# A change to a kernel

A Trainium2 kernel in raw Bass. Each change is traced through the code before it is run; then its result is given, and at the end why.

## The inputs

From the reference program:

~~~python
D_MODEL = 1024
BATCH = 1
SEQ = 512
DEPTH = 1
SSM_HEADS = 16
SSM_HEAD_DIM = 64
SSM_WIDTH = SSM_HEADS * SSM_HEAD_DIM
SSM_GROUPS = 2
SSM_STATE = 128
CONV_WIDTH = 4
CHUNK = 128
CONV_DIM = SSM_WIDTH + 2 * SSM_GROUPS * SSM_STATE
ATT_HEADS = 16
ATT_HEAD_DIM = 64
ATT_WIDTH = ATT_HEADS * ATT_HEAD_DIM
Q_BLOCK = 128
MIX_WIDTH = SSM_WIDTH + ATT_WIDTH
D_FF = 4 * D_MODEL
SPLITS = [SSM_WIDTH,
          SSM_WIDTH + CONV_DIM,
          SSM_WIDTH + CONV_DIM + SSM_HEADS,
          SSM_WIDTH + CONV_DIM + SSM_HEADS + ATT_WIDTH,
          SSM_WIDTH + CONV_DIM + SSM_HEADS + 2 * ATT_WIDTH,
          SSM_WIDTH + CONV_DIM + SSM_HEADS + 3 * ATT_WIDTH]
IN_COLS = SPLITS[-1] + ATT_HEADS
DEEPNORM_ALPHA = (2.0 * DEPTH) ** 0.25
DEEPNORM_BETA = (8.0 * DEPTH) ** -0.25
LN_EPS = 1e-5
RMS_EPS = 1e-5
HEAD_DIM = 64
N_Q_HEADS = 8
N_KV_HEADS = 2
Q_REP = N_Q_HEADS // N_KV_HEADS
ATTN_WIDTH = N_Q_HEADS * HEAD_DIM
KV_WIDTH = N_KV_HEADS * HEAD_DIM
WINDOW = 128
def setup_inputs(seed=0):
    out = dict(first_inputs(seed))
    for name, value in second_inputs(seed + 1).items():
        if name != "x":
            out[name + "_2"] = value
    return out
def setup_inputs(seed=0):
    import zlib
    import numpy as np
    out = dict(_drawn_inputs(seed))
    spreads = {}
    factors = {'conv_b': 6.241,
     'ln1_b': 2.981,
     'ln2_b': 3.117,
     'b_in_2': 3.012,
     'sinks_2': 50.595,
     'ln_v_g_2': 5.92,
     'ln_v_b_2': 25.869,
     'b_spatial_2': 4.199,
     'b_router_2': 3.664,
     'b_gate_2': 8.0,
     'b_up_2': 8.0,
     'b_down_2': 6.376,
     'ln2_b_2': 2.851,
     'b_out_2': 2.905}
    for name, (base, spread) in spreads.items():
        noise = np.random.default_rng([zlib.crc32(name.encode()), seed]).standard_normal(out[name].shape)
        drawn = base * np.exp(spread * noise) if base else spread * noise
        out[name] = __import__('jax').numpy.asarray(drawn.astype(out[name].dtype))
    for name, factor in factors.items():
        out[name] = (out[name] * factor).astype(out[name].dtype)
    return out
~~~

## The kernel

This version passes the check below. Parts that the changes do not touch are left out, as marked.

~~~python
from contextlib import ExitStack
import concourse.bass as bass
from concourse import mybir
F32 = mybir.dt.float32
BF16 = mybir.dt.bfloat16
I32 = mybir.dt.int32
U32 = mybir.dt.uint32
ALU = mybir.AluOpType
ACT = mybir.ActivationFunctionType
AX_X = mybir.AxisListType.X
P = 128
D = 1024
S = 512
T = S // P
KB = D // P
HALF = 512
# ... lines 17 to 30 left out
EXPERTS = 32
# ... lines 32 to 36 left out
CAP = 64
MAX_SLOTS = S * TOP_K // CAP + EXPERTS - 1
LIST = MAX_SLOTS + 1
MOST = S // CAP
SLOT = 4096
RING = 4
# ... lines 43 to 77 left out
class Weights:
# ... lines 79 to 91 left out
    def view(self, key):
# ... lines 93 to 95 left out
        at = (n % RING) * SLOT
# ... lines 97 to 102 left out
    def load(self, sp, keys):
        for key in keys:
# ... lines 105 to 112 left out
            at = (n % RING) * SLOT
# ... lines 114 to 123 left out
    def step(ins):
        count[0] += 1
        ins.then_inc(sem, 1)
        eng.wait_ge(sem, count[0])
    return step
def bc_mid(ap, n):
    return ap.unsqueeze(1).to_broadcast([ap.shape[0], n, ap.shape[-1]])
def bc_last(ap, n):
    return ap.unsqueeze(2).to_broadcast([ap.shape[0], ap.shape[-1], n])
# ... lines 133 to 137 left out
        def sb(name, shape, dt=F32):
            return ctx.enter_context(nc.sbuf_tensor(name, shape, dt))
        sem = G.sem
# ... lines 141 to 152 left out
        ps = G.ps
# ... lines 154 to 283 left out
def stage_streams(nc, A, G):
    with ExitStack() as ctx:
        def sb(name, shape, dt=F32):
            return ctx.enter_context(nc.sbuf_tensor(name, shape, dt))
        sem = G.sem
        ps = G.ps
# ... lines 290 to 300 left out
        rows = sb("sum_rows", [48, S])
# ... lines 302 to 381 left out
        def _(pe):
# ... lines 383 to 410 left out
            def sums():
# ... lines 412 to 415 left out
                for t in range(T):
                    at = slice(t * P, (t + 1) * P)
# ... lines 418 to 523 left out
def stage_mixer(nc, A, G):
# ... lines 525 to 528 left out
    with ExitStack() as ctx:
        def sb(name, shape, dt=F32):
            return ctx.enter_context(nc.sbuf_tensor(name, shape, dt))
        sem = G.sem
        ps = G.ps
# ... lines 534 to 653 left out
        def _(pe):
# ... lines 655 to 708 left out
            def ssm_in(n):
                c, g = n // 2, n % 2
                at = slice(c * P, (c + 1) * P)
# ... lines 712 to 778 left out
        def _(dve):
# ... lines 780 to 829 left out
            def ssm_out(n):
                c, g = n // 2, n % 2
                at = slice(c * P, (c + 1) * P)
# ... lines 833 to 881 left out
        def sem(x):
            return G.sem(f"{name}_{x}")
        self.nc, self.G, self.gain, self.shift = nc, G, gain, shift
        self.u_ok, self.var_ok, self.root_ok = sem("u_ok"), sem("var_ok"), sem("root_ok")
        self.normed, self.step, self.gain_in = sem("normed"), sem("step"), sem("gain_in")
# ... lines 887 to 895 left out
        nc, X = self.nc, self.G.X
# ... lines 897 to 907 left out
        nc, X = self.nc, self.G.X
# ... lines 909 to 913 left out
        nc, X = self.nc, self.G.X
# ... lines 915 to 920 left out
def stage_out(nc, A, G):
    with ExitStack() as ctx:
        def sb(name, shape, dt=F32):
            return ctx.enter_context(nc.sbuf_tensor(name, shape, dt))
        sem = G.sem
        ps = G.ps
# ... lines 927 to 929 left out
        sq_ok, added, ss_done, ss_read, rt_ok, r_ok, scaled = (sem(x) for x in (
            "sq_ok", "sq_added", "ss_done", "ss_read", "rms_root", "rms_ok", "scaled"))
        a_done, y_done, ya_ok, y_read, x_in, turned, h_ok = (sem(x) for x in (
# ... lines 933 to 967 left out
        def _(pe):
            def half(t, banks, k0, done):
# ... lines 970 to 1008 left out
        def _(dve):
# ... lines 1010 to 1028 left out
            gate = G.gate[:, 0, :].rearrange("p (h n) -> p h n", h=2)
# ... lines 1030 to 1094 left out
def stage_ffn(nc, A, G):
    with ExitStack() as ctx:
        def sb(name, shape, dt=F32):
            return ctx.enter_context(nc.sbuf_tensor(name, shape, dt))
        sem = G.sem
        ps = G.ps
# ... lines 1101 to 1135 left out
        def _(sp):
            ln.load(sp)
            G.W.upto(sp, G.W.index[("q2",)] + RING)
            sp.wait_ge(G.y_zeroed, 16 * (-(-(LIST - EXPERTS) * CAP // P)))
# ... lines 1140 to 1143 left out
        def _(act):
# ... lines 1145 to 1148 left out
            for g in range(FG):
                for j in range(2):
                    act.wait_ge(seven.done, seven.product(2 * g, "P1", j))
                    nc.scalar.copy(result("C21", j), bank(2 * g, "P1", j)).then_inc(seven.p1_kept, 1)
                for name in seven.ORDER if g == 0 else ():
                    for j in range(2):
                        act.wait_ge(seven.done, seven.product(1, name, j))
                        nc.scalar.copy(kept(name)[:, j, :], bank(1, name, j)).then_inc(seven.kept_act, 1)
            def copy_x(t):
                act.wait_ge(turned, t + 1)
                for half in range(2 if t < T - 1 else 1):
                    nc.scalar.copy(G.hT[:, 4 * half:4 * half + 4, t * P:(t + 1) * P],
                                   ps[:, 2 * (t % 2) + half, :].rearrange("p (k n) -> p k n", n=P)).then_inc(h_ok, 1)
# ... lines 1162 to 1170 left out
        def _(pe):
            def landed(f):
                for h in range(2):
                    G.W.wait(pe, (("up", "down")[f % 2], f // 2, h))
            def operands_ready(f, name):
                g = f // 2
                if name in ("P1", "P2" if f % 2 else "P3"):
                    G.W.wait(pe, (("up", "down")[f % 2], g, 0 if name == "P1" else 1))
# ... lines 1179 to 1201 left out
            def seven_products(f):
                for name in seven.ORDER:
                    operands_ready(f, name)
                    x, y = x_operand(f, seven.X_OF[name]), y_operand(f, seven.Y_OF[name])
                    for j in range(2):
# ... lines 1207 to 1212 left out
                        else:
                            for b in range(2):
                                at = (2 * j + b) * P
# ... lines 1216 to 1253 left out
        def _(dve):
# ... lines 1255 to 1262 left out
            def up(g):
# ... lines 1264 to 1266 left out
                for h in range(2):
                    G.W.wait(dve, ("up", g, h))
# ... lines 1269 to 1298 left out
            def down(g):
                f = 2 * g + 1
                y = lambda name: y_operand(f, name)
                def keep(*names):
                    for name in names if g else ():
                        for j in range(2):
                            rows = kept(name)[:, j, :]
                            dve.wait_ge(seven.done, seven.product(f, name, j))
                            seven.wait_kept(dve, g - 1, name, j)
                            nc.vector.tensor_tensor(rows, rows, bank(f, name, j), ALU.add).then_inc(seven.kept_dve, 1)
# ... lines 1309 to 1337 left out
            dve.wait_ge(ln.gain_in, 32)
            for t in range(T):
                x, mv = G.X[:, t, :], ln.mv
                for h in range(2):
                    n = 2 * t + h
                    at = slice(h * HALF, (h + 1) * HALF)
                    add(n)
                    dve.wait_ge(dn_read, n + 1)
                    nc.vector.tensor_tensor(out_rows(t, h), out_rows(t, h), G.gate[:, 1, at], ALU.mult).then_inc(gated, 1)
# ... lines 1347 to 1352 left out
                nc.vector.tensor_scalar(mv[:, t, 2:3], mv[:, t, 1:2], EPS, None, ALU.add).then_inc(ln.var_ok, 1)
                nc.vector.scalar_tensor_tensor(out=x, in0=x, scalar=mv[:, t, 0:1], in1=ln.gb[:, 0, :], op0=ALU.subtract,
                                               op1=ALU.mult).then_inc(ln.normed, 1)
                dve.wait_ge(ln.root_ok, t + 1)
# ... lines 1357 to 1361 left out
            nc.vector.tensor_copy(G.hT[:, 4:8, (T - 1) * P:], ps[:, 3, :].rearrange("p (k n) -> p k n", n=P)).then_inc(h_ok, 1)
def stage_second(nc, A, G):
    NB = 2 * T
    with ExitStack() as ctx:
        def sb(name, shape, dt=F32):
            return ctx.enter_context(nc.sbuf_tensor(name, shape, dt))
        sem = G.sem
        ps = G.ps
# ... lines 1370 to 1383 left out
        bsp = sb("b_spatial_cols", [P, 8])
        tb = sb("token_bias", [P, 1152])
# ... lines 1386 to 1391 stand in the diff
        q = {x: sem("s2_" + x) for x in names}
        iota_i = sb("iota_int", [P, P], I32)
        tok_i = sb("token_int", [P, T], I32)
        place_i = sb("rank_of_place_int", [P, EXPERTS], I32)
# ... lines 1396 to 1398 left out
        def _(sp):
            w = [(sinks[:], A["sinks_2"][0:1, :].to_broadcast([P, Q_HEADS])),
# ... lines 1401 to 1403 left out
                 (lnr[:, 0, :], A["ln_v_g_2"][0:1, :].to_broadcast([P, HALF])),
                 (lnr[:, 1, :], A["ln_v_b_2"][0:1, :].to_broadcast([P, HALF])),
                 (b_out[:], A["b_out_2"][0:1, :].to_broadcast([P, D]))]
            for dst, src in w:
                sp.dma_start(dst, src).then_inc(q["params"], 16)
            ln.load(sp)
# ... lines 1410 to 1415 stand in the diff
                             G.X[:, t, :]).then_inc(G.h_out, 16)
        @block.gpsimd
        def _(pool):
            nc.gpsimd.iota(iota_i[:], pattern=[[1, P]], base=0, channel_multiplier=0).then_inc(q["iota_ok"], 1)
            nc.gpsimd.iota(tok_i[:], pattern=[[P, T]], base=0, channel_multiplier=1).then_inc(q["iota_ok"], 1)
            nc.gpsimd.iota(place_i[:, 0:FIXED], pattern=[[1, FIXED]], base=EXPERTS - FIXED, channel_multiplier=0)\
# ... lines 1422 to 1427 left out
            for n in range(NB):
# ... lines 1429 to 1433 left out
                if n == NB - 2:
                    pool.wait_ge(q["gn_mid"], 1)
                    for i, op in ((0, ALU.mult), (1, ALU.add)):
                        nc.gpsimd.tensor_tensor(g[:], g[:], bc_mid(lnr[:, i, :], T), op).then_inc(q["gn_ok"], 1)
                        pool.wait_ge(q["gn_ok"], i + 1)
        @block.scalar
        def _(act):
# ... lines 1441 to 1469 left out
            for b in range(2):
                act.wait_ge(q["sgT_done"], 2 * b + 2)
                nc.scalar.copy(mixT[:, 4 + 2 * b + 1, :], ps[:, 4 + 2 * b + 1, :]).then_inc(q["sgT_ok"], 1)
            def copy_x(t):
                act.wait_ge(q["turned"], t + 1)
                for half in range(2 if t < T - 1 else 1):
                    nc.scalar.copy(G.hT[:, 4 * half:4 * half + 4, t * P:(t + 1) * P],
                                   ps[:, 4 + half, :].rearrange("p (k n) -> p k n", n=P)).then_inc(q["h_ok"], 1)
            ln.root(act, 0)
            ln.root(act, 1)
            copy_x(0)
            ln.root(act, 2)
# ... lines 1482 to 1487 stand in the diff
            G.W.wait(pe, ("q2",))
            w = G.W.view(("q2",))
            for j in range(4):
                for k in range(KB):
                    for a in range(2):
                        m = nc.tensor.matmul(ps[HEAD * a:HEAD * a + HEAD, j, :], w[:, k, 256 * a + HEAD * j:256 * a + HEAD * (j + 1)],
                                             G.hT[:, k, :], start=(k == 0), stop=(k == KB - 1))
# ... lines 1495 to 1561 left out
            def spatial_turned():
# ... lines 1563 to 1565 left out
                nc.tensor.transpose(ps[:, 7, 0:8], bsp_rows[:], G.ident[0:8, 0:8]).then_inc(q["wt_done"], 1)
# ... lines 1567 to 1600 left out
            def out(t):
                if t >= 2:
                    pe.wait_ge(q["y_read"], t - 1)
# ... lines 1604 to 1629 left out
            pe.wait_ge(G.router_in, 32)
            router(0)
            turn_x(1)
# ... lines 1633 to 1638 stand in the diff
        @block.vector
        def _(dve):
            table = chain(dve, q["table_ok"])
            dve.wait_ge(q["iota_ok"], 3 + PERIOD)
            nc.vector.tensor_copy(G.place[:], place_i[0:EXPERTS, :])
            table(nc.vector.tensor_copy(G.iota[:], iota_i[:]))
# ... lines 1645 to 1687 left out
            def spatial_weights():
                dve.wait_ge(q["wt_done"], 1)
                for h in range(2):
                    nc.vector.tensor_tensor(wspT[:, 4 * h:4 * h + 4, :], ps[:, 4 + h, :].rearrange("p (g n) -> p g n", n=P),
                                            bc_mid(G.tri[:], 4), ALU.mult).then_inc(q["wt_ok"], 1)
# ... lines 1693 to 1704 left out
            def gate_scaled():
                dve.wait_ge(q["groot_ok"], 1)
                step(nc.vector.reciprocal(gs[:, 3, :], gs[:, 2, :]))
                nc.vector.tensor_tensor(g3, g3, bc_last(gs[:, 3, :], HEAD), ALU.mult).then_inc(q["gn_mid"], 1)
# ... lines 1709 to 1745 left out
            def finish(t):
# ... lines 1747 to 1749 left out
                nc.vector.tensor_tensor(x2, x2, ps[:, 2 * (t % 2):2 * (t % 2) + 2, :], ALU.add).then_inc(q["y_read"], 1)
                dve.wait_ge(q["y_read"], t + 1)
# ... lines 1752 to 1754 left out
                nc.vector.tensor_scalar(mv[:, t, 2:3], mv[:, t, 1:2], EPS, None, ALU.add).then_inc(ln.var_ok, 1)
                nc.vector.scalar_tensor_tensor(out=x, in0=x, scalar=mv[:, t, 0:1], in1=ln.gb[:, 0, :], op0=ALU.subtract,
                                               op1=ALU.mult).then_inc(ln.normed, 1)
                dve.wait_ge(ln.root_ok, t + 1)
# ... lines 1759 to 1773 left out
            dve.wait_ge(ln.gain_in, 32)
# ... lines 1775 to 1777 left out
            dve.wait_ge(G.router_in, 32)
# ... lines 1779 to 1786 left out
def stage_route(nc, A, G):
    TK = T * TOP_K
    E = EXPERTS
    ctx = G.stage
    def sb(name, shape, dt=F32):
        return ctx.enter_context(nc.sbuf_tensor(name, shape, dt))
    sem = G.sem
    ps = G.ps
    X = G.experts
    top, idx, neg = G.top, G.top_at, G.neg_top
    iota, rank, steps, tok, tok2, upper, place = G.iota, G.rank, G.steps, G.tok, G.tok2, G.upper, G.place
# ... lines 1798 to 1802 left out
    mem = sb("members", [P, T, E])
    cmpn = sb("count_steps", [P, E, MOST - 1])
# ... lines 1805 to 1812 left out
    slothot = sb("slot_token_gate", [P, TK, 2, LIST])
    G.late_tiles = [colhot[:, 4 * n:4 * n + 4, :].rearrange("p a s -> p (a s)") for n in range(4)]
    G.late_tiles += [slothot[:, 4 * n:4 * n + 4].rearrange("p a b s -> p (a b s)") for n in range(4)]
    nrow = sb("slots_row", [P, E])
    key = sb("order_key", [E, E])
# ... lines 1818 to 1824 stand in the diff
    Z = sb("slot_places", [E, LIST])
    upto = sb("upto_row", [P, 2, E])
    sef = sb("slot_expertf", [P, LIST])
    new = sb("slot_new", [P, LIST])
    names = "step exp_ok mem_ok cnt_done hot_ok hot_used list_done".split()
    q = {x: sem("rt_" + x) for x in names}
    share = sb("gate_matrix", [P, T, E])
# ... lines 1832 to 1836 left out
    place_ok, tab_ok, before_ok, Z_ok, hop, list_ok = (sem("rt_" + x) for x in (
        "place_ok", "tab_ok", "before_ok", "slot_places_ok", "hop", "list_ok"))
    G.list_ok, G.list_done = list_ok, q["list_done"]
    G.share_turned = share_turned = sem("rt_share_turned")
# ... lines 1841 to 1852 stand in the diff
        pool.wait_ge(first_ids_ok, 1)
        nc.gpsimd.indirect_dma_start(X.xg[:], None, G.h_dram[:, :], bass.IndirectOffsetOnAxis(X.ids[:, 0:1], 0))\
# ... lines 1855 to 1876 stand in the diff
        m.then_inc(first_listed, 1)
        one = G.ones[0:E, :]
        pe.wait_ge(place_ok, 1)
        nc.tensor.matmul(ps[:, 6, 0:E], one, diag[:], start=True, stop=True).then_inc(hop, 1)
        pe.wait_ge(tab_ok, 1)
# ... lines 1882 to 1903 stand in the diff
        step = chain(dve, q["step"])
        nc.vector.memset(new[:, 0:1], 0.0)
        step(nc.vector.tensor_copy(idxf[:], idx[:, :, 0:TOP_K]))
        step(nc.vector.tensor_tensor(oh[:], bc_mid(iota[:, 0:E], TK), bc_last(idxf[:].rearrange("p t k -> p (t k)"), E),
# ... lines 1908 to 1914 stand in the diff
        step(nc.vector.tensor_tensor(first_at[:], ps[:, 1, 0:T * E].rearrange("p (t e) -> p t e", e=E)[:, :, 0], others[:],
# ... lines 1916 to 1923 stand in the diff
        step(nc.vector.tensor_scalar(nrow[:], nrow[:], 1.0, None, ALU.add))
        eye, numbers, own = G.ident[0:E, 0:E], iota[0:E, 0:E], tok[0:E, 0:1]
# ... lines 1926 to 1939 left out
        nc.vector.tensor_scalar(tab[:, 1, :], M[:], own, None, ALU.mult).then_inc(tab_ok, 1)
# ... lines 1941 to 1944 left out
        dve.wait_ge(hop, 1)
# ... lines 1946 to 1949 left out
        dve.wait_ge(hop, 2)
        nc.vector.tensor_copy(upto[:], ps[:, 7, 0:2 * E].rearrange("p (a e) -> p a e", e=E))
        step(nc.vector.tensor_copy(u_col[:], ps[0:E, 7, 2 * E:2 * E + 1]))
        nc.vector.tensor_scalar(Z[:], iota[0:E, 0:LIST], u_col[:, 0:1], None, ALU.is_ge).then_inc(Z_ok, 1)
# ... lines 1954 to 1962 left out
        dve.wait_ge(hop, 3)
# ... lines 1964 to 1968 left out
        for h in range(2):
            at = slice(8 * h, 8 * h + 8)
# ... lines 1971 to 1979 left out
        nc.vector.scalar_tensor_tensor(out=rowf[:], in0=sl[:], scalar=float(CAP), in1=col[:], op0=ALU.mult, op1=ALU.add)
        step(nc.vector.tensor_scalar(final[:], upto[:, 0, E - 1:E], -2.0, None, ALU.add))
        step(nc.vector.tensor_scalar(kept[:], sl[:], final[:, 0:1], float(2 * LIST * CAP), ALU.is_ge, ALU.mult))
        step(nc.vector.tensor_tensor(rowf[:], rowf[:], kept[:], ALU.add))
        nc.vector.tensor_scalar(G.choice_row[:], rowf[:], float(MAX_SLOTS * CAP), None, ALU.min)
        for m in range(2):
# ... lines 1986 to 1994 stand in the diff
        dve.wait_ge(q["list_done"], 1)
# ... lines 1996 to 2020 stand in the diff
        w = self.A[("w_gate_2", "w_up_2", "w_down_2")[m]][0]
# ... lines 2022 to 2039 stand in the diff
                self.load(sp, m, c, 0)
def stage_experts(nc, A, G):
    X = G.experts
    PARTS = X.PARTS
    ctx = G.stage
    def sb(name, shape, dt=F32):
        return ctx.enter_context(nc.sbuf_tensor(name, shape, dt))
    sem = G.sem
    ps = G.ps
# ... lines 2049 to 2051 left out
    gt, up, sg = (x.rearrange("p (k c) -> p k c", c=CAP) for x in G.late_tiles[3:6])
    hT, xTu = (x.rearrange("p (j n) -> p j n", n=P) for x in G.late_tiles[6:8])
# ... lines 2054 to 2060 stand in the diff
    final_hot = [G.hT[:, m, :] for m in range(2)]
    y_last = gate_tok
    away, final_at = sb("tile_starts", [P, T]), sb("final_token_at", [P, 2, T])
# ... lines 2064 to 2070 stand in the diff
    stats = sb("ln2b_stats", [P, T, 2, 6])
    mv = sb("ln2b_mv", [P, T, 4])
    gain_shift = G.hT[:, 4:8, :].rearrange("p (a k) s -> p a (k s)", a=2)
    moved = [sem(f"ex_gate_moved{c}") for c in range(PARTS)]
    used = [[sem(f"ex_{x}_used{c}") for c in range(PARTS)] for x in ("gate", "up", "down")]
# ... lines 2076 to 2091 left out
    def _(sp):
# ... lines 2093 to 2095 left out
        sp.wait_ge(G.list_ok, 1)
# ... lines 2097 to 2111 left out
        for a, name in enumerate(("ln2_g_2", "ln2_b_2")):
            sp.dma_start(gain_shift[:, a, :], A[name][0:1, :].to_broadcast([P, D])).then_inc(q["gain_in"], 16)
        for t in range(T):
            sp.wait_ge(q["scaled"], t + 1)
            sp.dma_start(A["out"][0, t * P:(t + 1) * P, :], G.X[:, t, :]).then_inc(q["out_done"], 16)
        sp.wait_ge(q["out_done"], 16 * T)
    @block.gpsimd
    def _(pool):
# ... lines 2120 to 2123 left out
        def gather(i):
            at = slice(i, i + 1) if isinstance(i, int) else bass.ds(i, 1)
            nc.gpsimd.tensor_copy(ids[:], G.slot_tokens[:, at]).then_inc(q["ids_ok"], 1)
# ... lines 2127 to 2138 left out
        pool.wait_ge(G.list_ok, 1)
        gather(1)
        last = loop(pool, body)
        before = pool.value_load(G.last_slot[0:1, 1:2], min_val=EXPERTS - 2, max_val=MAX_SLOTS - 2)
# ... lines 2143 to 2145 left out
        pool.wait_ge(G.y_out, before * 32)
        nc.gpsimd.tensor_tensor(tick[:, 2:3], tick[:, 0:1], tick[:, 0:1], ALU.add).then_inc(q["stored"], 1)
        pool.wait_ge(q["stored"], 1)
        for n in range(T * TOP_K):
            if n == KB:
                pool.wait_ge(q["g_done"], last + 1)
                nc.gpsimd.tensor_tensor(tick[:, 2:3], tick[:, 0:1], tick[:, 0:1], ALU.add).then_inc(q["stored"], 1)
                pool.wait_ge(q["stored"], 2)
            nc.gpsimd.indirect_dma_start(plain(n), None, G.y_dram[:, :],
                                         bass.IndirectOffsetOnAxis(G.choice_row[:, n:n + 1], 0)).then_inc(row_in[n], 16)
    @block.scalar
    def _(act):
# ... lines 2158 to 2163 left out
        def x_for_gate(i):
            act.wait_ge(q["x_turned"], i + 1)
            nc.scalar.copy(flat(xTg), ps[:, B_X, :]).then_inc(q["xg_ok"], 1)
        def x_for_up(i):
            nc.scalar.copy(flat(xTu), ps[:, B_X, :]).then_inc(q["xu_ok"], 1)
        def gate_copy(i):
# ... lines 2170 to 2172 left out
            nc.scalar.copy(side_by_side(gate_tok), paired(ps[:, B_G, :])).then_inc(q["g_copied"], 1)
        def up_copy(i):
# ... lines 2175 to 2177 left out
            nc.scalar.copy(side_by_side(up_tok), paired(ps[:, B_U, :])).then_inc(q["u_copied"], 1)
# ... lines 2179 to 2181 left out
        def store(i):
            act.wait_ge(q["y_ok"], i + 1)
            for h in range(2):
                act.dma_start(G.y_dram[bass.ds(i * CAP, CAP), h * HALF:(h + 1) * HALF],
                              y[h * CAP:(h + 1) * CAP, :]).then_inc(G.y_out, 16)
        def move_gate(i):
            at = G.slot_source[0:1, i:i + 1] if isinstance(i, int) else G.slot_source[0:1, bass.ds(i, 1)]
# ... lines 2189 to 2196 left out
        def body(i, first):
# ... lines 2198 to 2200 left out
            if not (isinstance(i, int) and i == 0):
                store(i - 1)
# ... lines 2203 to 2214 stand in the diff
        act.wait_ge(G.list_ok, 1)
        move_gate(1)
# ... lines 2217 to 2225 left out
        nc.scalar.activation(tick[:, 3:4], tick[:, 0:1], ACT.Sqrt).then_inc(q["root_ok"], 1)
        for t in range(T):
            act.wait_ge(q["var_ok"], t + 1)
            nc.scalar.activation(mv[:, t, 2:3], mv[:, t, 2:3], ACT.Sqrt).then_inc(q["root_ok"], 1)
    @block.tensor
    def _(pe):
# ... lines 2232 to 2236 left out
        def turn_x(i, prologue=False):
            pe.wait_ge(G.xg_in, i * 16 + 16)
            if not prologue:
                pe.wait_ge(q["xu_ok"], i)
# ... lines 2241 to 2251 left out
        def product(lhs, bank, m, parts, landed, slot=None):
# ... lines 2253 to 2264 left out
        def down(i, landed, free):
            pe.wait_ge(q["hT_ok"], i + 1)
            if isinstance(i, int) and i == 0:
                pe.wait_ge(q["bias_added"], T)
# ... lines 2269 to 2274 stand in the diff
            pe.wait_ge(q["xg_ok"], i + 1)
            pe.wait_ge(q["g_copied"], i)
            product(xTg, B_G, 0, range(PARTS // 2), now, i)
            if first:
                pe.wait_ge(q["bias_added"], T)
# ... lines 2280 to 2282 left out
            down(i - 1, before, not first)
            turn_gate(i)
            pe.wait_ge(q["xu_ok"], i + 1)
            pe.wait_ge(q["u_copied"], i)
            product(xTu, B_U, 1, range(PARTS), now)
        turn_x(0, True)
# ... lines 2289 to 2306 stand in the diff
        def from_slot(t, rows_from, hot, start, stop):
            for h in range(2):
                rows = slice(h * CAP, (h + 1) * CAP)
                m = nc.tensor.matmul(ps[:, SUMS[t] + h, :], hot[rows, t * P:(t + 1) * P], rows_from[rows, :],
# ... lines 2311 to 2320 left out
        pe.wait_ge(q["bias_added"], T)
        pe.wait_ge(q["y_ok"], last)
# ... lines 2323 to 2328 left out
        pe.wait_ge(q["y_ok"], last + 1)
# ... lines 2330 to 2335 left out
    @block.vector
    def _(dve):
# ... lines 2338 to 2344 stand in the diff
            cols = columns(i, 0)
            dve.wait_ge(q["g_turned"], i + 1)
# ... lines 2347 to 2351 left out
        def hidden(i):
            cols = columns(i, 1)
            dve.wait_ge(q["u_turned"], i + 1)
            nc.vector.tensor_tensor(up, turned_product(B_UT), cols, ALU.add).then_inc(q["u_biased"], 1)
            dve.wait_ge(q["u_biased"], i + 1)
            nc.vector.tensor_scalar(up, up, 7.0, -7.0, ALU.min, ALU.max).then_inc(q["u_clamped"], 1)
# ... lines 2358 to 2361 left out
            nc.vector.scalar_tensor_tensor(out=hT.rearrange("p j (h c) -> p (j h) c", c=CAP), in0=up, scalar=1.0,
                                           in1=gt, op0=ALU.add, op1=ALU.mult).then_inc(q["hT_ok"], 1)
        def result(i, first, to=y):
            dve.wait_ge(q["d_done"], i + 1)
            if not first and to is y:
                dve.wait_ge(G.y_out, i * 32)
# ... lines 2368 to 2374 stand in the diff
                .then_inc(q["bias_added"], 1)
        def body(i, first):
# ... lines 2377 to 2379 left out
            gate(i)
        dve.wait_ge(G.h_out, 16 * T)
# ... lines 2382 to 2391 stand in the diff
        for m in range(2):
            nc.vector.tensor_scalar(final_at[:, m, :], away[:], G.slot_place[:, bass.ds(last - m, 1)], None, ALU.add)\
                .then_inc(at_ok, 1)
        for m in range(2):
            dve.wait_ge(at_ok, m + 1)
            nc.vector.tensor_tensor(final_hot[m].rearrange("p (t n) -> p t n", n=P), bc_mid(G.iota[:], T),
                                    bc_last(final_at[:, m, :], P), ALU.is_equal).then_inc(hot_ok, 1)
        step = chain(dve, q["step"])
# ... lines 2400 to 2404 left out
        dve.wait_ge(q["bias_added"], T)
# ... lines 2406 to 2409 left out
        dve.wait_ge(q["gain_in"], 32)
        for t in range(T):
# ... lines 2412 to 2419 left out
            nc.vector.tensor_scalar(mv[:, t, 2:3], mv[:, t, 1:2], EPS, None, ALU.add).then_inc(q["var_ok"], 1)
            nc.vector.scalar_tensor_tensor(out=x, in0=x, scalar=mv[:, t, 0:1], in1=gain_shift[:, 0, :], op0=ALU.subtract,
                                           op1=ALU.mult).then_inc(q["centred"], 1)
            dve.wait_ge(q["root_ok"], t + 2)
            step(nc.vector.reciprocal(mv[:, t, 3:4], mv[:, t, 2:3]))
            dve.wait_ge(q["centred"], t + 1)
            nc.vector.scalar_tensor_tensor(out=x, in0=x, scalar=mv[:, t, 3:4], in1=gain_shift[:, 1, :], op0=ALU.mult,
                                           op1=ALU.add).then_inc(q["scaled"], 1)
def make_shared(nc, ctx, A):
    def sb(name, shape, dt=F32):
        return ctx.enter_context(nc.sbuf_tensor(name, shape, dt))
    def sem(name):
        return ctx.enter_context(nc.semaphore(name))
    G = Shared()
    G.ps = ctx.enter_context(nc.psum_tensor("banks", [P, 8, HALF], F32))
    G.ident, G.tri, G.strict, G.ones, G.late = (sb(x, [P, P]) for x in ("ident", "tri", "strict", "ones", "late"))
    G.ident_bf, G.causal_bf, G.before_bf = (sb(x, [P, P], BF16) for x in ("ident_bf", "causal_bf", "before_bf"))
    G.pcol = sb("param_cols", [P, P])
    G.mod2 = sb("mod2_cols", [P, 2 * KB])
    G.c_act = sb("c_act", [P, KB])
    G.hT = sb("hT", [P, KB, S])
    G.sums_dram = nc.dram_tensor("running_sums", [32, S], F32)
    G.h_dram = nc.dram_tensor("h_halves", [2 * S, HALF], F32)
    G.y_dram = nc.dram_tensor("expert_rows", [LIST * CAP, D], F32)
# ... lines 2444 to 2450 stand in the diff
        G.stage = ctx
        G.block = ctx.enter_context(nc.Block())
        stage_route(nc, A, G)
        stage_experts(nc, A, G)
def run_stage(nc, A, G, stage, last=False):
    with ExitStack() as ctx:
        made = []
        def sem(name):
            made.append(ctx.enter_context(nc.semaphore(name)))
            return made[-1]
        G.sem = sem
# ... lines 2462 to 2468 left out
def build(nc, A):
    with ExitStack() as ctx:
        G = make_shared(nc, ctx, A)
        def sbc(c, name, shape, dt=F32):
            return c.enter_context(nc.sbuf_tensor(name, shape, dt))
        with ExitStack() as first:
# ... lines 2475 to 2491 left out
                G.X = ctx.enter_context(nc.sbuf_tensor("X", [P, T, D], F32, side="right"))
# ... lines 2493 to 2497 left out
            G.w_router = ctx.enter_context(nc.sbuf_tensor("w_router", [P, KB, EXPERTS], F32, side="right"))
            G.b_router = ctx.enter_context(nc.sbuf_tensor("b_router", [P, EXPERTS], F32, side="right"))
            G.logits = ctx.enter_context(nc.sbuf_tensor("router_logits", [P, T, EXPERTS], F32, side="right"))
            G.top = ctx.enter_context(nc.sbuf_tensor("top8", [P, T, 8], F32, side="right"))
            G.top_at = ctx.enter_context(nc.sbuf_tensor("top8_index", [P, T, 8], U32, side="right"))
            G.iota, G.rank, G.steps, G.tok, G.tok2, G.upper, G.place = (
# ... lines 2504 to 2509 stand in the diff
        G.choice_row = sbc(ctx, "choice_row", [P, T * TOP_K], I32)
        G.slot_tokens = sbc(ctx, "slot_tokens", [P, LIST], I32)
        G.slot_bias = sbc(ctx, "slot_bias_at", [P, LIST], I32)
        G.slot_need = sbc(ctx, "slot_need", [P, LIST], I32)
        G.end_slot = sbc(ctx, "end_slot", [P, EXPERTS], I32)
        G.slot_gates = sbc(ctx, "slot_gates", [P, LIST])
        G.slot_place = sbc(ctx, "slot_token_place", [P, LIST])
        G.order = sbc(ctx, "expert_order", [P, EXPERTS], I32)
        G.slot_source = sbc(ctx, "slot_source", [P, LIST], I32)
        G.last_slot = sbc(ctx, "last_slot", [P, 2], I32)
# ... lines 2520 to 2546 left out
~~~

## The check

Each version is built for the chip and then run in the instruction-level simulator with its race detector on. The run must end, and the outputs must be finite and agree with the reference within bounds. A version can fail by a data race, a semaphore race, a deadlock, NaN or inf, wrong values, a read of memory that it has not written, or a refusal by the build. The simulator fills memory that was never written with NaN and refuses most reads of bytes that still belong to an earlier tile.

## Change 1, to the kernel above

~~~diff
--- before.py
+++ after.py
@@ -1386,6 +1386,8 @@
         lnr = sb("gate_norm_rows", [P, 2, HALF])
         gs = sb("gate_stats", [P, 4, 32])
         b_out = sb("b_out_row", [P, D])
+        bias_rows = sb("expert_bias_rows", [EXPERTS, 2, D])
+        bias_rows_in, bias_turned = sem("expert_bias_rows_in"), sem("expert_bias_turned")
         names = ("params fm_done q_ok k_ok v_ok tm_done tm_read gelu_ok lg_done max_ok neg_ok exp_ok esink_ok sum_ok rinv_ok "
                  "p_ok pt_done pt_read pv_done pv_read wt_done wt_ok gstep gsq_ok groot_ok gn_mid gn_mid2 gn_ok sg_done sg_ok "
                  "sgT_done sgT_ok y_done y_read turned h_ok sm_step out_b pre_ok rl_done rl_read rl_step top_ok iota_ok table_ok").split()
@@ -1410,6 +1412,8 @@
             G.W.upto(sp, len(G.W.plan))
             sp.dma_start(G.w_router[:], A["w_router_2"][0].rearrange("(k p) n -> p k n", p=P)).then_inc(G.router_in, 16)
             sp.dma_start(G.b_router[:], A["b_router_2"][0:1, :].to_broadcast([P, EXPERTS])).then_inc(G.router_in, 16)
+            for m, name in enumerate(("b_gate_2", "b_up_2")):
+                sp.dma_start(bias_rows[:, m, :], A[name][0]).then_inc(bias_rows_in, 16)
             for t in range(T):
                 sp.wait_ge(ln.ready, t + 1)
                 sp.dma_start(G.h_dram[2 * t * P:2 * (t + 1) * P, :].rearrange("(p h) n -> p (h n)", h=2),
@@ -1482,6 +1486,9 @@
             copy_x(1)
             ln.root(act, 3)
             copy_x(2)
+            act.wait_ge(bias_turned, 1)
+            nc.scalar.copy(G.bias_T[:].rearrange("p (e q) -> p q e", q=2 * KB),
+                           ps[:, 0, :].rearrange("p (q e) -> p q e", e=EXPERTS)).then_inc(G.bias_ok, 1)
             copy_x(3)
         @block.tensor
         def _(pe):
@@ -1633,6 +1640,14 @@
             out(3)
             router(1)
             turn_x(2)
+            pe.wait_ge(q["y_read"], 3)
+            pe.wait_ge(bias_rows_in, 32)
+            for m in range(2):
+                for n in range(KB):
+                    rows = paired_rows(bias_rows[:, m, (n % 2) * HALF:(n % 2 + 1) * HALF], n // 2)
+                    x = nc.tensor.matmul(ps[:, 0, (m * KB + n) * EXPERTS:(m * KB + n + 1) * EXPERTS], rows,
+                                         G.ident[0:EXPERTS, 0:EXPERTS], start=True, stop=True)
+            x.then_inc(bias_turned, 1)
             router(2)
             turn_x(3)
             router(3)
@@ -1818,7 +1833,12 @@
     sq = sb("order_square", [E, E])
     n_col, k_col, r_col, p_col, u_col = (sb(x, [E, 1]) for x in (
         "slots_col", "key_col", "rank_col", "place_col", "upto_col"))
-    M = X.place_onehot
+    M = sb("place_onehot", [E, E])
+    cum = G.hT[:, 5, 0:(T + 1) * E].rearrange("p (t e) -> p t e", e=E)
+    cum_ok = sem("rt_members_before_ok")
+    s_col, e_col = sb("slots_start_col", [E, 1]), sb("slots_end_col", [E, 1])
+    own_slots = sb("slot_expert_rows", [E, LIST])
+    own_ok = G.own_ok = sem("rt_slot_experts_ok")
     diag = sb("place_diag", [E, E])
     tab = sb("upto_and_order", [E, 2, E])
     before = sb("slots_before", [E, E])
@@ -1841,12 +1861,12 @@
     share_ok, tables_ok = (sem("rt_" + x) for x in ("share_ok", "gate_matrix_T_ok"))
     G.share_T_ok = tables_ok
     G.bias_sum = sem("rt_bias_sum")
-    bias_turned = G.bias_turned = sem("rt_bias_turned")
     block = G.block
     @block.sync
     def _(sp):
-        sp.dma_start(X.b_down[:], A["b_down_2"][0]).then_inc(X.down_rows_in, 16)
         X.prefetch(sp)
+        for t in range(T):
+            sp.dma_start(X.b_down[t * E:(t + 1) * E, :], A["b_down_2"][0]).then_inc(X.down_rows_in, 16)
     @block.gpsimd
     def _(pool):
         pool.wait_ge(G.h_out, 16 * T)
@@ -1855,22 +1875,15 @@
             .then_inc(G.xg_in, 16)
     @block.scalar
     def _(act):
-        for m, name in enumerate(("b_gate_2", "b_up_2")):
-            act.dma_start(X.b_rows[:, m, :], A[name][0]).then_inc(X.rows_in[m], 16)
         for t in range(T):
             nc.scalar.activation(ex[:, t, :], top[:, t, 0:TOP_K], ACT.Exp, bias=neg[:, t:t + 1],
                                  accum_out=gsum[:, 0, t:t + 1]).then_inc(q["exp_ok"], 1)
     @block.tensor
     def _(pe):
-        pe.wait_ge(q["mem_ok"], 1)
-        for t in range(T):
-            for b in range(t):
-                nc.tensor.matmul(ps[:, 1, t * E:(t + 1) * E], G.ones[:], mem[:, b, :], start=(b == 0), stop=False)
-            m = nc.tensor.matmul(ps[:, 1, t * E:(t + 1) * E], G.strict[:], mem[:, t, :], start=(t == 0), stop=True)
-        m.then_inc(q["cnt_done"], 1)
-        for t in range(T):
-            m = nc.tensor.matmul(ps[:, 2, 0:E], G.ones[:], mem[:, t, :], start=(t == 0), stop=(t == T - 1))
-        m.then_inc(q["cnt_done"], 1)
+        pe.wait_ge(cum_ok, T + 1)
+        nc.tensor.matmul(ps[:, 1, 0:(T + 1) * E], G.ones[:], cum.rearrange("p t e -> p (t e)"), start=True, stop=False)
+        nc.tensor.matmul(ps[:, 1, 0:T * E], G.strict[:], mem[:].rearrange("p t e -> p (t e)"), start=False, stop=True)\
+            .then_inc(q["cnt_done"], 1)
         pe.wait_ge(first_hot_ok, 1)
         for t in range(T):
             m = nc.tensor.matmul(ps[:, 3, 0:1], first_hot[:, t, :], tok2[:, t:t + 1], start=(t == 0), stop=(t == T - 1))
@@ -1882,22 +1895,24 @@
         nc.tensor.matmul(ps[:, 7, 0:2 * E], one, tab[:].rearrange("p a e -> p (a e)"), start=True, stop=True)
         nc.tensor.matmul(ps[0:E, 7, 2 * E:2 * E + 1], tab[:, 0, :], G.ones[0:E, 0:1], start=True, stop=True)\
             .then_inc(hop, 1)
-        X.turn_bias(pe, ps, 0)
         pe.wait_ge(before_ok, 1)
-        nc.tensor.matmul(ps[:, 6, 2 * E:3 * E], one, before[:], start=True, stop=True).then_inc(hop, 1)
+        nc.tensor.matmul(ps[:, 6, 2 * E:3 * E], one, before[:], start=True, stop=True)
+        nc.tensor.matmul(ps[0:E, 6, 3 * E:3 * E + 1], before[:], G.ones[0:E, 0:1], start=True, stop=True).then_inc(hop, 1)
         pe.wait_ge(Z_ok, 1)
         nc.tensor.matmul(ps[:, 7, 4 * E:4 * E + LIST], one, Z[:], start=True, stop=True).then_inc(hop, 1)
-        X.turn_bias(pe, ps, 1).then_inc(bias_turned, 1)
     def list_products(pe):
         pe.wait_ge(share_ok, 1)
         for t in range(T):
-            x = nc.tensor.transpose(ps[0:E, 5, t * P:(t + 1) * P], share[:, t, :], G.ident[:])
+            x = nc.tensor.matmul(ps[t * E:(t + 1) * E, 5, 0:P], share[:, t, :], G.ident[:], start=True, stop=True,
+                                 tile_position=(0, t * E))
         x.then_inc(share_turned, 1)
         for c in range(TK):
             pe.wait_ge(q["hot_ok"], c // 8 + 1)
             x = nc.tensor.matmul(ps[:, 4, 0:2 * LIST], colhot[:, c, :],
                                  slothot[:, c].rearrange("p a s -> p (a s)"), start=(c == 0), stop=(c == TK - 1))
         x.then_inc(q["list_done"], 1)
+        pe.wait_ge(own_ok, 1)
+        nc.tensor.matmul(ps[:, 2, 0:LIST], G.ones[0:E, :], own_slots[:], start=True, stop=True).then_inc(hop, 1)
     G.list_products = list_products
     @block.vector
     def _(dve):
@@ -1908,7 +1923,11 @@
                                      ALU.is_equal))
         nc.vector.tensor_reduce(mem[:], oh[:].rearrange("p (t k) e -> p t e k", k=TOP_K), AX_X, ALU.add)\
             .then_inc(q["mem_ok"], 1)
+        nc.vector.memset(cum[:, 0, :], 0.0).then_inc(cum_ok, 1)
         dve.wait_ge(q["mem_ok"], 1)
+        for t in range(T):
+            dve.wait_ge(cum_ok, t + 1)
+            nc.vector.tensor_tensor(cum[:, t + 1, :], cum[:, t, :], mem[:, t, :], ALU.add).then_inc(cum_ok, 1)
         nc.vector.tensor_scalar(others[:], mem[:, :, 0], -float(2 * S), float(2 * S), ALU.mult, ALU.add).then_inc(others_ok, 1)
         dve.wait_ge(others_ok, 1)
         dve.wait_ge(q["cnt_done"], 1)
@@ -1916,8 +1935,7 @@
                                      ALU.add))
         nc.vector.tensor_tensor(first_hot, bc_mid(rank[:], T), bc_last(first_at[:], P), ALU.is_equal)\
             .then_inc(first_hot_ok, 1)
-        dve.wait_ge(q["cnt_done"], 2)
-        step(nc.vector.tensor_tensor(cmpn[:], bc_last(ps[:, 2, 0:E], MOST - 1), bc_mid(steps[:], E), ALU.is_gt))
+        step(nc.vector.tensor_tensor(cmpn[:], bc_last(ps[:, 1, T * E:(T + 1) * E], MOST - 1), bc_mid(steps[:], E), ALU.is_gt))
         step(nc.vector.tensor_reduce(nrow[:], cmpn[:], AX_X, ALU.add))
         dve.wait_ge(first_listed, 1)
         nc.vector.tensor_scalar(X.ids[:], ps[:, 3, 0:1], upper[:, 0:1], None, ALU.add).then_inc(first_ids_ok, 1)
@@ -1986,9 +2004,13 @@
             nc.vector.tensor_scalar(G.last_slot[:, m:m + 1], upto[:, 0, E - 1:E], -1.0 - m, None, ALU.add)
         nc.vector.tensor_copy(G.end_slot[:], upto[:, 0, :])
         nc.vector.tensor_copy(G.order[:], upto[:, 1, :])
+        step(nc.vector.tensor_copy(s_col[:], ps[0:E, 6, 3 * E:3 * E + 1]))
+        step(nc.vector.tensor_tensor(e_col[:], s_col[:], n_col[:], ALU.add))
+        step(nc.vector.tensor_scalar(own_slots[:], iota[0:E, 0:LIST], s_col[:, 0:1], own, ALU.is_ge, ALU.mult))
+        nc.vector.scalar_tensor_tensor(out=own_slots[:], in0=iota[0:E, 0:LIST], scalar=e_col[:, 0:1], in1=own_slots[:],
+                                       op0=ALU.is_lt, op1=ALU.mult).then_inc(own_ok, 1)
         dve.wait_ge(hop, 4)
         step(nc.vector.tensor_scalar(sef[:], ps[:, 7, 4 * E:4 * E + LIST], float(E - 1), None, ALU.min))
-        nc.vector.tensor_scalar(G.slot_bias[:], sef[:], 2.0 * KB, None, ALU.mult)
         nc.vector.tensor_scalar(G.slot_need[:], sef[:], 16.0, 16.0, ALU.mult, ALU.add)
         step(nc.vector.tensor_tensor(new[:, 1:], sef[:, 1:], sef[:, 0:LIST - 1], ALU.subtract))
         nc.vector.tensor_scalar(G.slot_source[:], new[:], float(3 * KB * D), None, ALU.mult)
@@ -1996,25 +2018,23 @@
         nc.vector.tensor_copy(G.slot_gates[:], ps[:, 4, LIST:2 * LIST])
         nc.vector.tensor_scalar(G.slot_place[:], ps[:, 4, 0:LIST], 0.5, None, ALU.mult).then_inc(place_list_ok, 1)
         nc.vector.tensor_scalar(G.slot_tokens[:], ps[:, 4, 0:LIST], upper[:, 0:1], None, ALU.add).then_inc(list_ok, 1)
+        dve.wait_ge(hop, 5)
+        nc.vector.tensor_scalar(G.slot_bias[:], ps[:, 2, 0:LIST], 2.0 * KB, None, ALU.mult).then_inc(own_ok, 1)
+        dve.wait_ge(own_ok, 2)
 def paired_rows(src, j):
     half = src[:, (j // 2) * 2 * P:(j // 2 + 1) * 2 * P]
     return half.rearrange("p (n k) -> p k n", k=2)[:, j % 2, :]
 class Experts:
     MATS = 3
     PARTS = 4
-    B_BIAS = 2
     def __init__(self, nc, ctx, A, G):
         self.nc, self.A = nc, A
         self.ring = ctx.enter_context(nc.sbuf_tensor("expert_ring", [P, self.MATS + 1, KB, D], F32))
-        self.bias_T = ctx.enter_context(nc.sbuf_tensor("expert_bias_T", [P, EXPERTS * 2 * KB], F32))
-        self.b_down = ctx.enter_context(nc.sbuf_tensor("b_down_rows", [EXPERTS, D], F32))
-        self.place_onehot = ctx.enter_context(nc.sbuf_tensor("place_onehot", [EXPERTS, EXPERTS], F32))
-        self.b_rows = G.hT[0:EXPERTS, 0:4, :].rearrange("p (m k) s -> p m (k s)", m=2)
-        self.rows_in = [ctx.enter_context(nc.semaphore(f"{x}_bias_rows_in")) for x in ("gate", "up")]
+        self.b_down = ctx.enter_context(nc.sbuf_tensor("b_down_rows", [P, D], F32))
         self.xg = ctx.enter_context(nc.sbuf_tensor("slot_x", [P, HALF], F32))
         self.ids = ctx.enter_context(nc.sbuf_tensor("slot_ids", [P, 1], I32))
         self.down_rows_in = ctx.enter_context(nc.semaphore("down_bias_rows_in"))
-        self.share_T = ctx.enter_context(nc.sbuf_tensor("gate_matrix_T", [EXPERTS, S], F32))
+        self.share_T = ctx.enter_context(nc.sbuf_tensor("gate_matrix_T", [P, P], F32))
         self.landed = [[ctx.enter_context(nc.semaphore(f"expert_landed{m}_{c}")) for c in range(self.PARTS)]
                        for m in range(self.MATS)]
     def load(self, sp, m, c, e, place=None):
@@ -2022,18 +2042,10 @@
         k0, nk = c * KB // self.PARTS, KB // self.PARTS
         src = w[bass.ds(e, 1), k0 * P:(k0 + nk) * P, :].rearrange("a (p k) n -> p (a k) n", p=P)
         sp.dma_start(self.ring[:, m if place is None else place, k0:k0 + nk, :], src).then_inc(self.landed[m][c], 16)
-    def bias_product(self, ps, t, b):
-        for h in range(2):
-            x = self.nc.tensor.matmul(ps[:, b + h, :], self.share_T[:, t * P:(t + 1) * P],
-                                      self.b_down[:, h * HALF:(h + 1) * HALF], start=True, stop=True)
-        return x
-    def turn_bias(self, pe, ps, m):
-        pe.wait_ge(self.rows_in[m], 16)
-        for k in range(KB):
-            rows = paired_rows(self.b_rows[:, m, (k % 2) * HALF:(k % 2 + 1) * HALF], k // 2)
-            x = self.nc.tensor.matmul(ps[:, self.B_BIAS, (m * KB + k) * EXPERTS:(m * KB + k + 1) * EXPERTS],
-                                      rows, self.place_onehot[:], start=True, stop=True)
-        return x
+    def bias_product(self, ps, t, h, b):
+        rows = slice(t * EXPERTS, (t + 1) * EXPERTS)
+        return self.nc.tensor.matmul(ps[:, b, :], self.share_T[rows, :], self.b_down[rows, h * HALF:(h + 1) * HALF],
+                                     start=True, stop=True, tile_position=(t * EXPERTS, 0))
     def prefetch(self, sp):
         for m in range(self.MATS):
             for c in range(self.PARTS):
@@ -2054,7 +2066,7 @@
     tick = sb("tick", [1, 4])
     names = ("tick_ok ids_ok x_turned xg_ok xu_ok g_copied u_copied g_turned u_turned g_biased g_clamped sg_ok gated "
              "u_biased u_clamped hT_ok bias_added "
-             "y_ok stored bias_ok gain_in var_ok root_ok centred scaled step out_done").split()
+             "y_ok stored gain_in var_ok root_ok centred scaled step out_done").split()
     q = {x: sem("ex_" + x) for x in names}
     held = sem("ex_held")
     row_in = [sem(f"ex_row_in{c}") for c in range(T * TOP_K)]
@@ -2064,7 +2076,7 @@
     away_ok, at_ok, hot_ok, summed, merged = (sem("ex_" + x) for x in (
         "tile_starts_ok", "final_token_ok", "final_hot_ok", "tile_summed", "tile_merged"))
     SUMS = (4, 2, 6, 0)
-    BIAS_BANKS = (6, 4, 6, 4)
+    BIAS_BANKS = (6, 2, 6, 4)
     BY_DVE = 2
     def plain(n):
         return X.ring[:, X.MATS, n, :] if n < KB else X.ring[:, 0, n - KB, :]
@@ -2203,12 +2215,9 @@
             sigmoid(i)
             up_copy(i)
             x_for_up(i + 1)
-        act.wait_ge(G.bias_turned, 1)
-        nc.scalar.copy(X.bias_T[:].rearrange("p (e q) -> p q e", q=2 * KB),
-                       ps[:, X.B_BIAS, :].rearrange("p (q e) -> p q e", e=EXPERTS)).then_inc(q["bias_ok"], 1)
         x_for_gate(0)
         act.wait_ge(G.share_turned, 1)
-        nc.scalar.copy(X.share_T[:], ps[0:EXPERTS, 5, :]).then_inc(G.share_T_ok, 1)
+        nc.scalar.copy(X.share_T[:], ps[:, 5, 0:P]).then_inc(G.share_T_ok, 1)
         act.wait_ge(G.list_done, 1)
         x_for_up(0)
         gate_copy(0)
@@ -2269,6 +2278,11 @@
             if free:
                 pe.wait_ge(q["y_ok"], i)
             product(hT, B_D, 2, range(PARTS), landed)
+        def bias_sums(half):
+            for h in range(2):
+                for t in (2 * half, 2 * half + 1):
+                    x = X.bias_product(ps, t, h, BIAS_BANKS[t] + h)
+            x.then_inc(G.bias_sum, 1)
         def body(i, first):
             now = need(pe, i)
             before = need(pe, i - 1)
@@ -2289,18 +2303,16 @@
         pe.wait_ge(q["xg_ok"], 1)
         product(xTg, B_G, 0, range(PARTS), 16)
         G.list_products(pe)
-        pe.wait_ge(X.down_rows_in, 16)
+        pe.wait_ge(X.down_rows_in, 16 * T)
         pe.wait_ge(G.share_T_ok, 1)
-        pe.wait_ge(G.list_ok, 1)
-        X.bias_product(ps, 0, BIAS_BANKS[0]).then_inc(G.bias_sum, 1)
+        pe.wait_ge(G.own_ok, 2)
+        pe.wait_ge(q["xu_ok"], 1)
+        bias_sums(0)
         turn_gate(0)
-        pe.wait_ge(q["xu_ok"], 1)
         product(xTu, B_U, 1, range(PARTS), 16)
         pe.wait_ge(q["g_biased"], 1)
-        X.bias_product(ps, 1, BIAS_BANKS[1]).then_inc(G.bias_sum, 1)
-        for t in range(2, T):
-            pe.wait_ge(q["bias_added"], t - 1)
-            X.bias_product(ps, t, BIAS_BANKS[t]).then_inc(G.bias_sum, 1)
+        pe.wait_ge(q["bias_added"], 2)
+        bias_sums(1)
         turn_x(1)
         last = loop(pe, body)
         turn_up(last)
@@ -2338,7 +2350,7 @@
         def columns(i, which):
             src = G.slot_bias[0:1, i:i + 1] if isinstance(i, int) else G.slot_bias[0:1, bass.ds(i, 1)]
             at = dve.value_load(src, min_val=0, max_val=(EXPERTS - 1) * 2 * KB)
-            return X.bias_T[:, bass.ds(at + which * KB, KB)].unsqueeze(2).to_broadcast([P, KB, CAP])
+            return G.bias_T[:, bass.ds(at + which * KB, KB)].unsqueeze(2).to_broadcast([P, KB, CAP])
         def turned_product(bank):
             return ps[:, bank, :].rearrange("p (k c) -> p k c", c=CAP)
         def gate(i):
@@ -2368,7 +2380,7 @@
             at = slice(i, i + 1) if isinstance(i, int) else bass.ds(i, 1)
             nc.vector.tensor_scalar(to, ps[:, B_D, :], G.slot_gates[:, at], None, ALU.mult).then_inc(q["y_ok"], 1)
         def add_bias(t):
-            dve.wait_ge(G.bias_sum, t + 1)
+            dve.wait_ge(G.bias_sum, t // 2 + 1)
             x = G.X[:, t, :].rearrange("p (h n) -> p h n", h=2)
             b = BIAS_BANKS[t]
             nc.vector.scalar_tensor_tensor(out=x, in0=x, scalar=ALPHA, in1=ps[:, b:b + 2, :], op0=ALU.mult, op1=ALU.add)\
@@ -2382,10 +2394,11 @@
         dve.wait_ge(G.list_ok, 1)
         nc.vector.tensor_scalar(away[:], G.iota[:, 0:T], -float(P), None, ALU.mult).then_inc(away_ok, 1)
         add_bias(0)
-        dve.wait_ge(q["bias_ok"], 1)
+        add_bias(1)
+        dve.wait_ge(G.bias_ok, 1)
         gate(0)
-        for t in range(1, T):
-            add_bias(t)
+        add_bias(2)
+        add_bias(3)
         last = loop(dve, body)
         dve.wait_ge(away_ok, 1)
         dve.wait_ge(G.place_list_ok, 1)
@@ -2444,7 +2457,7 @@
     G.h_out, G.y_out, G.y_zeroed = sem("h_out"), sem("y_out"), sem("y_zeroed")
     G.sums_out, G.decays_ok, G.dtf_in = sem("sums_out"), sem("decays_ok"), sem("dtf_in")
     G.gate_bias_in, G.xg_in = sem("gate_bias_in"), sem("xg_in")
-    G.router_in = sem("router_in")
+    G.router_in, G.bias_ok = sem("router_in"), sem("expert_bias_ok")
     return G
 def stage_route_and_experts(nc, A, G):
     with ExitStack() as ctx:
@@ -2504,6 +2517,7 @@
                 ctx.enter_context(nc.sbuf_tensor("route_" + name, shape, F32, side="right"))
                 for name, shape in (("iota", [P, P]), ("rank", [P, P]), ("steps", [P, MOST - 1]), ("tok", [P, T]),
                                     ("tok2", [P, T]), ("upper", [P, 1]), ("place", [EXPERTS, EXPERTS])))
+            G.bias_T = ctx.enter_context(nc.sbuf_tensor("expert_bias_T", [P, EXPERTS * 2 * KB], F32, side="right"))
             G.neg_top = ctx.enter_context(nc.sbuf_tensor("neg_top", [P, T], F32, side="right"))
             run_stage(nc, A, G, stage_second)
         G.gates = sbc(ctx, "choice_gates", [P, T, TOP_K])
~~~

### Trace

1. The diff, hunk by hunk.
- stage_second: new `bias_rows` [32, 2, 1024] (8 KiB a partition), semaphores `bias_rows_in` and `bias_turned`.
- SP: two loads into `bias_rows`, +16 each.
- ACT: between `copy_x(2)` and `copy_x(3)`, a copy of bank 0 to `G.bias_T`, then `G.bias_ok`.
- PE: after `turn_x(2)`, 16 matmuls into bank 0.
- stage_route: own `M`, `cum` in `G.hT[:, 5, 0:160]`, `s_col`, `e_col`, `own_slots`, `own_ok`. `b_down` is loaded four times. The counts become two matmuls in bank 1. New hop products go to bank 6 column 96 and bank 2. `share` is turned into bank 5 by quadrant.
- DVE: `cum` chain, `own_slots`, late `slot_bias`.
- Experts: `share_T` [128, 128], `b_down` [128, 1024], row-tiled `bias_product`, removals.
- stage_experts: `BIAS_BANKS` (6, 2, 6, 4), `bias_sums` in halves, `xu_ok` wait moved up, `add_bias` regrouped.
- make_shared, build: `G.bias_ok`, and `G.bias_T` (2 KiB, right side).

2. Bias rows. Who writes them before PE reads? SP gives 16 + 16, and PE waits `bias_rows_in` 32, the full total of both DMAs. `paired_rows` takes a [32, 512] slice and `n // 2` in 0..3, yielding [32, 128] at step 2. The rhs is `ident[0:32, 0:32]`, so each output is [128, 32]. For m=1, n=7 the columns are 480:512, so the bank is exactly filled. Each matmul is a lone start=True product, and clearing bits leaves the other columns' data.

3. Is bank 0 free? `out(2)` wrote banks 0 and 1, `finish(2)` reads them and increments `y_read` to 3, and PE waits 3. `out(3)` lies in banks 2 and 3, and `turn_x` in 4 and 5 per `ps[:, 4 + half, :]`. The router's bank is not printed. ACT waits `bias_turned` 1 before reading. Could the waits cross? PE reaches the bias products after `turn_x(2)` without needing `copy_x(3)`, and ACT's `copy_x(2)` needs only `turned` 3. No cycle appears.

4. Layout of `bias_T`: the source is (q e) and the destination (e q) with q = 16. Expert e's gate columns sit at 16e..16e+7 and its up columns at 16e+8..16e+15, matching `at + which * KB`. The order is now by expert id, where it was by place before; `slot_bias` must follow (step 7).

5. Counts. The memset makes `cum_ok` 1. t=0 waits 1, writes cum[1] = mem[0], gives 2. t=2 waits 3 and writes cum[3]. t=3 waits 4, writes cum[4], gives 5. PE waits T+1 = 5. `mem` is covered too, since DVE waited `mem_ok` before the chain. The ones product fills columns 0:160 with start=True. The strict product adds to 0:128 with start=False, where the bits are set. Columns t*32.. hold all earlier tiles plus the strict part, and 128:160 hold the totals. No stop=True matmul writes those 32 columns; the Trainium skill's PSUM page says last_mm has no observable effect on hardware, and the read waits `cnt_done` 1, carried by the second matmul. The old wait for 2 is removed along with its increment.

6. Does `cum` in `hT[:, 5]` collide? The printed `final_hot` uses 0 and 1. `gain_shift` uses 4:8, but its load stands on SP after `list_ok`, and `list_ok` comes after DVE has received `cnt_done`. `first_hot` is a view whose place is not printed.

7. Slot experts. `before.T @ ones` gives for column j the same sum that `one.T @ before` puts in the row, so `s_col[j]` is the slots before expert j. `s_col` is read after `hop` 3, whose increment rides on the new matmul. Then e_col = s_col + n_col. `own_slots` is (s >= start) * id, then (s < end) * that. Take start 5, end 7, id 9: slots 5 and 6 give 9 and all others 0. Summed over partitions, each slot gets its expert id, and slots past the end get 0, inside value_load's range. Each step before the last is chained through `step`. The scalars are [32, 1] fp32 pointers starting at partition 0, so one quadrant.

8. Hop counts: place 1, tab 2, before 3, Z 4, own 5. Does PE waiting `own_ok` 1 block DVE? The first `own_ok` increment precedes `dve.wait_ge(hop, 4)` and the `list_done` wait, so no. DVE then waits `hop` 5 after `list_ok`, writes `slot_bias`, and waits `own_ok` 2. `columns` on DVE reads it later, in order behind that wait. The remaining `list_ok` consumers printed do not read `slot_bias`.

9. `share` turn. Each matmul has lhsT [128, 32] and output partitions 32t..32t+31 with column tile 32t, which the Trainium skill's TensorE page requires to match the output's start partition. All share one row tile, so one bank is allowed. ACT copies 128 partitions after `share_turned`, and all four quadrants are written.

10. Bias products. For t=3, `share_T[96:128]` and `b_down[96:128]` both start at 96, row tile 96. Four DMAs give 64, and PE waits 16 * T. Different row tiles of one tiling mode may not write one bank and quadrant at the same time. bias_sums(0) writes 6 (t=0), 2 (t=1), 7 (t=0), 3 (t=1): one row tile per bank. bias_sums(1) writes 6, 4, 7, 5, after `bias_added` 2. The single increment on the last matmul suffices, since matmuls complete in order.

11. Do banks 2 and 3 hold something live at bias_sums(0)? The own product in 2 has been read once `own_ok` is 2. The list in bank 4 was read by an earlier DVE instruction. `B_X`, `B_G`, `B_U` are not printed. Old products of t=1..3 ran behind the U product in banks 4 to 7 without waiting for its copy, so U lies in 0..3. G's product in the first body precedes its `bias_added` wait, which puts G there too. If X is 3, the moved `xu_ok` wait is what frees it, and `turn_x(1)` comes after `bias_added` 2. Were U in 2 or 3, its product would overwrite t=1's bias before DVE read it, since only `turn_gate(0)` lies between. The printed lines do not place U; the moved wait fits X in the pair with G and U in 0 and 1. This remains open but not shown.

12. Waits on the new halves. DVE: add_bias(0) and (1) both wait `bias_sum` 1, then gate(0) needs `g_turned` 1 from `turn_gate(0)`, which PE issues right after. PE then waits `g_biased` 1 and `bias_added` 2, both supplied. add_bias(2) and (3) wait `bias_sum` 2, giving `bias_added` 4 = T. Before bias_sums(1) reuses 4 and 5, the turned gate has been read under `g_biased` 1. No cycle.

13. Space: the expert stage shrinks by 1.5 KiB in `share_T` and grows by about 256 bytes. stage_second grows by 10 KiB, total not formable. The uses of `rows_in`, `b_rows`, `X.bias_T` and `q["bias_ok"]` in the printed lines are all gone.

14. Weighing. No printed line shows a certain fault. The riskiest new access is t=1's bias product in banks 2 and 3, closed by `own_ok` 2 and the moved `xu_ok` 1 provided G and U lie elsewhere. Next are the 8 KiB in stage_second and the group columns that no stop=True matmul writes. The forecast is a pass, with a bank race as the chief alternative.

Verdict before the run: it passes the check (chance of passing: 75 in 100).

### Result

The version passed the check. It also gave the right result on a Trainium2 chip.

## Why change 1 passed

A near version failed with a data race:

~~~text
PsumBankConflict: PSUM bank conflict (core 0): PE WRITE(banks) and the earlier DVE READ(banks) both use PSUM bank 7, partitions 0-31, and nothing orders them: the earlier instruction is DVE instruction #1199 and engine PE is only synchronized with DVE instructions through #1198.
Prior Instruction I-7076 : DVE TensorScalarPtr wait:S[rt_hop]>=4 out=[dt.float32@slot_expertf_set:[[64, 128], [1, 64]]] in=[dt.float32@banks_set+3712:[[4096, 128], [1, 64]], 31] op0=AluOpType.min reverse0=False op1=AluOpType.bypass reverse1=False apply_transpose=False is_tensor_scalar_addr=False is_scalar_tensor_tensor=False is_tensor_tensor_scan=False negate_second_output=False  update:S[rt_step]++1
[cut]
~~~

From that version to this one:

~~~diff
--- before.py
+++ after.py
@@ -1913,5 +1913,5 @@
         x.then_inc(q["list_done"], 1)
         pe.wait_ge(own_ok, 1)
-        nc.tensor.matmul(ps[:, 7, 0:LIST], G.ones[0:E, :], own_slots[:], start=True, stop=True).then_inc(hop, 1)
+        nc.tensor.matmul(ps[:, 2, 0:LIST], G.ones[0:E, :], own_slots[:], start=True, stop=True).then_inc(hop, 1)
     G.list_products = list_products
     @block.vector
@@ -2020,5 +2020,5 @@
         nc.vector.tensor_scalar(G.slot_tokens[:], ps[:, 4, 0:LIST], upper[:, 0:1], None, ALU.add).then_inc(list_ok, 1)
         dve.wait_ge(hop, 5)
-        nc.vector.tensor_scalar(G.slot_bias[:], ps[:, 7, 0:LIST], 2.0 * KB, None, ALU.mult).then_inc(own_ok, 1)
+        nc.vector.tensor_scalar(G.slot_bias[:], ps[:, 2, 0:LIST], 2.0 * KB, None, ALU.mult).then_inc(own_ok, 1)
         dve.wait_ge(own_ok, 2)
 def paired_rows(src, j):
~~~

The easiest place to break is the fifth product, which PE issues after `pe.wait_ge(own_ok, 1)`. That count is reached when DVE finishes `own_slots`, one instruction before DVE computes `sef` from `ps[:, 7, 4 * E:4 * E + LIST]`. So `own_ok` 1 says nothing about that read, and the `list_done` products issued earlier wait on `hot_ok`, which does not follow it either.

The near version put the product in bank 7. Its message names the pair: a PE write against DVE #1199, which waits `S[rt_hop]>=4` and reads `banks_set+3712`, that is 7 * 512 + 128. PE was ordered only through #1198, which fits the `own_ok` increment. The columns differ (0:64 against 128:192), but the Trainium skill's PSUM page says two engines collide per bank and quadrant, disjoint columns included. That rule decides the case, and the message applies it.

Here the product goes to `ps[:, 2, 0:LIST]`. The change took the counts out of bank 2 and moved the bias turning to `ps[:, 0, ...]` in the earlier stage, so no printed route instruction other than the product's own read still reads bank 2. The product's own read waits `hop` 5, and PE reuses the bank only after `own_ok` 2. The passing kernel had no fifth product behind such an early wait.

The trace in hindsight. The decisive place was passed by. Step 8 tested `own_ok` 1 only for a deadlock, and step 11 covered what follows the bank 2 product. Neither asked which DVE reads `own_ok` 1 leaves pending when the product is written. The closing facts of step 11 still hold: `own_ok` 2 orders its read before the bias products. Steps 3, 6 and 11 rested on left-out lines (the router's bank, the place of `first_hot`, `B_X`, `B_G`, `B_U`). The pass settles these for the check, as it does columns 128:160 of step 5 and the space of step 13. The chip run separately gave the right result.

To carry over. When a PE product is added behind a DVE semaphore, list the DVE reads that come after that increment and check that none in the product's PSUM bank and quadrant, whatever the columns, is left unordered with the product.
